# A change to a kernel

A Trainium2 kernel in raw Bass. Each change is traced through the code before it is run; then its result is given, and at the end why.

## The inputs

From the reference program:

~~~python
D_MODEL = 1024
BATCH = 1
SEQ = 512
DEPTH = 1
HEAD_DIM = 64
SB_HEADS = 8
SB_WIDTH = SB_HEADS * HEAD_DIM
RW_HEADS = 8
RW_WIDTH = RW_HEADS * HEAD_DIM
DECAY_LORA = 64
ICLR_LORA = 64
GATE_LORA = 160
N_BRANCHES = 2
SHIFT_WIDTH = 3 * RW_WIDTH + DECAY_LORA + ICLR_LORA + GATE_LORA
IN_COLS = 3 * SB_WIDTH + SHIFT_WIDTH + N_BRANCHES * D_MODEL
N_GROUPS = 4
EXPERTS_PER_GROUP = 8
N_EXPERTS = N_GROUPS * EXPERTS_PER_GROUP
TOP_K_IN_GROUP = 2
D_EXPERT = 512
Q_BLOCK = 128
NORM_EPS = 1e-6
GN_EPS = 64e-5
L2_EPS = 1e-12
kernel_name = 'hybrid_stickbreak_rwkv7_hmoe_block'
_drawn_inputs = setup_inputs
def setup_inputs(seed: int = 0) -> dict:
    key = jax.random.key(seed)
    ks = jax.random.split(key, 32)
    f32 = jnp.float32
    L = DEPTH
    def nrm(k, shape, scale):
        return jax.random.normal(k, shape, f32) * scale
    return {
        'x': nrm(ks[0], (BATCH, SEQ, D_MODEL), 1.0),
        'c': nrm(ks[1], (BATCH, D_MODEL), 1.0),
        'w_mod': nrm(ks[2], (L, D_MODEL, 6 * D_MODEL), 0.5 * D_MODEL ** -0.5),
        'b_mod': nrm(ks[3], (L, 6 * D_MODEL), 0.01),
        'norm_gains': 1.0 + nrm(ks[4], (L, 4, D_MODEL), 0.02),
        'w_in': nrm(ks[5], (L, D_MODEL, IN_COLS), D_MODEL ** -0.5),
        'gate_bias': nrm(ks[6], (L, N_BRANCHES * D_MODEL), 0.01),
        'shift_mu': jax.random.uniform(ks[7], (L, SHIFT_WIDTH), f32),
        'w0': nrm(ks[8], (L, RW_WIDTH), 0.5),
        'w_decay_up': nrm(ks[9], (L, DECAY_LORA, RW_WIDTH), 0.5 * DECAY_LORA ** -0.5),
        'a0': nrm(ks[10], (L, RW_WIDTH), 0.1),
        'w_iclr_up': nrm(ks[11], (L, ICLR_LORA, RW_WIDTH), ICLR_LORA ** -0.5),
        'w_gate_up': nrm(ks[12], (L, GATE_LORA, RW_WIDTH), GATE_LORA ** -0.5),
        'k_k': 0.85 + nrm(ks[13], (L, RW_WIDTH), 0.05),
        'k_a': 1.0 + nrm(ks[14], (L, RW_WIDTH), 0.05),
        'r_k': nrm(ks[15], (L, RW_HEADS, HEAD_DIM), 0.1),
        'lnx_w': 1.0 + nrm(ks[16], (L, RW_WIDTH), 0.02),
        'lnx_b': nrm(ks[17], (L, RW_WIDTH), 0.01),
        'w_o_sb': nrm(ks[18], (L, SB_WIDTH, D_MODEL), SB_WIDTH ** -0.5),
        'w_o_rw': nrm(ks[19], (L, RW_WIDTH, D_MODEL), RW_WIDTH ** -0.5),
        'w_out': nrm(ks[20], (L, D_MODEL, D_MODEL), D_MODEL ** -0.5),
        'w_group': nrm(ks[21], (L, D_MODEL, N_GROUPS), D_MODEL ** -0.5),
        'w_router': nrm(ks[22], (L, D_MODEL, N_EXPERTS), D_MODEL ** -0.5),
        'w_up1': nrm(ks[23], (L, N_EXPERTS, D_MODEL, D_EXPERT), D_MODEL ** -0.5),
        'w_up3': nrm(ks[24], (L, N_EXPERTS, D_MODEL, D_EXPERT), D_MODEL ** -0.5),
        'w_down': nrm(ks[25], (L, N_EXPERTS, D_EXPERT, D_MODEL), D_EXPERT ** -0.5),
    }
def setup_inputs(seed=0):
    import zlib
    import numpy as np
    out = dict(_drawn_inputs(seed))
    spreads = {}
    factors = {'gate_bias': 7.372, 'k_k': 4.407, 'lnx_w': 3.122, 'lnx_b': 8.0}
    for name, (base, spread) in spreads.items():
        noise = np.random.default_rng([zlib.crc32(name.encode()), seed]).standard_normal(out[name].shape)
        drawn = base * np.exp(spread * noise) if base else spread * noise
        out[name] = __import__('jax').numpy.asarray(drawn.astype(out[name].dtype))
    for name, factor in factors.items():
        out[name] = (out[name] * factor).astype(out[name].dtype)
    return out
~~~

## The kernel

This version passes the check below. Parts that the changes do not touch are left out, as marked.

~~~python
from contextlib import ExitStack
import numpy as np
import concourse.bass as bass
from concourse import mybir
F32 = mybir.dt.float32
F32R = mybir.dt.float32r
I32 = mybir.dt.int32
ALU = mybir.AluOpType
ACT = mybir.ActivationFunctionType
AX = mybir.AxisListType.X
P = 128
T = 512
D = 1024
KD = D // P
NT = T // P
W = 512
FT = W // P
HD = 64
# ... lines 19 to 21 left out
E = 32
EG = 8
NG = 4
CAP = 64
NSET = 3
LOOPED = 30
MAXO = 18
MAXB = LOOPED + MAXO + (E - LOOPED)
# ... lines 30 to 61 left out
def constants():
# ... lines 63 to 85 left out
    put("blk18", np.broadcast_to(LOOPED + np.arange(MAXO)[None, :], (P, MAXO)))
    put("dest", np.concatenate([p + P * np.arange(4)[None, :] + T * ch - NOWHERE for ch in range(2)], 1))
    put("half", p // 64)
    put("eps", np.broadcast_to(np.array([[1e-6, 64e-5, 1.0, 0.0]]), (P, 4)))
    return m
def build(nc, x, c, w_mod, b_mod, gains, w_in, gate_bias, shift_mu, w0, w_decay_up, a0, w_iclr_up, w_gate_up,
# ... lines 92 to 94 left out
    with ctx:
# ... lines 96 to 99 left out
        h2_dram = nc.dram_tensor("h2_rows", [T, D], F32, kind="Internal").ap()
        mod_dram = nc.dram_tensor("late_rows", [4, D], F32, kind="Internal").ap()
        ye_dram = nc.dram_tensor("choice_rows", [2 * T * 2, D // 2], F32, kind="Internal").ap()
        cst = sb("cst", [P, NCONST])
        par = sb("par", [P, NPAR])
        wr = sb("wr", [P, KD, NG + E])
        with (nc.sbuf_tensor("w_parts", [P, 2, 2, KD, P], F32R) as w_parts,
              nc.sbuf_tensor("between0", [P, 2 * 4096 + 3 * 2048], F32), nc.sbuf_tensor("h_upper", [P, KD, T], F32R) as h_hi,
              nc.sbuf_tensor("between1", [P, 2048], F32), nc.sbuf_tensor("h_lower", [P, KD, T], F32R) as h_lo):
# ... lines 109 to 112 left out
        arena = sb("arena", [P, 17, 2048])
        hT = arena[:, 15:17, :].rearrange("p a (k t) -> p (a k) t", t=T)
        tri_r = sb("tri_r", [P, 2, P], F32R)
        prow = sb("prow", [NROW, P])
        raw = sb("raw", [P, 2, T + 1])
        PC = sb("PC", [P, FT * NCH])
        ST = sb("ST", [P, 2, FT * HD])
        SDZ = sb("SDZ", [P, 2, FT * HD])
        SD, Zs = SDZ[:, 0, :], SDZ[:, 1, :]
        SAs = sb("SAs", [P, 2, FT * HD])
        rt = sb("rt", [P, 2048 // 4])
        routf = sb("routf", [P, 16])
        idx_i = sb("idx_i", [CAP, MAXB], I32)
        dst_i = sb("dst_i", [P, MAXB], I32)
        idx_now = sb("idx_now", [CAP, NSET], I32)
        dst_now = sb("dst_now", [P, NSET], I32)
        nblk_i = sb("nblk_i", [1, 24], I32)
        ps = ctx.enter_context(nc.psum_tensor("ps", [P, 8, 512], F32))
# ... lines 131 to 134 left out
        def V(name, i=None, n=1):
            a, w = PAR[name]
            return par[:, a:a + w] if i is None else par[:, a + i:a + i + n]
        def S(i, n=1):
# ... lines 139 to 168 left out
        silp = rt[:, 0:32 * KD].rearrange("p (k m) -> p k m", k=KD)
        acc_l = [raw[:, 0, 0:512], raw[:, 1, 0:512]] + [a[:, :, :].rearrange("p b n -> p (b n)") for a in (ST, SAs, SDZ)]
        acc_l += [rt[:, :], S(12, 1)[:, 1024:1536], S(12, 1)[:, 1536:2048]]
# ... lines 172 to 174 left out
        shift_wr = rt[:, 0:KD * (NG + E)].rearrange("p (k n) -> p k n", k=KD)
        shift_row = rt[:, 470:470 + NG + E]
        h2tok = S(5, 1).rearrange("p (b n) -> p b n", b=2)
        osb = raw[:, :, 1:T + 1]
        gates_rw = ring[:, 2, :].rearrange("p (k t) -> p k t", k=KD)
        gated = S(5, 1)[:, 0:1024].rearrange("p (b n) -> p b n", b=2)
        eset_up = [(ring[:, 0, :], ring[:, 1, :]), (S(8, 2), S(10, 2)), (S(0, 2), S(15, 2))]
        eset_down = [(ring[:, 2, 0:2048], ring[:, 2, 2048:4096]), (S(6, 1), S(7, 1)), (S(2, 1), S(5, 1))]
        hrow = [S(14, 1)[0:CAP, 0:D], S(14, 1)[0:CAP, D:2 * D], S(13, 1)[0:CAP, D:2 * D]]
# ... lines 184 to 191 stand in the diff
            q, o = k // 4, 512 * (k % 4)
            first, step = ((8, 2), (0, 15))[u - 1]
            return arena[:, first + q:first + q + step + 1:step, o:o + 512]
        row_out = raw[:, :, :].rearrange("p a n -> p (a n)")[:, 0:D]
        rsc = S(12, 1)
        selb = S(13, 1)[:, 0:2 * NT * MAXB].rearrange("p (c t b) -> p c t b", c=2, t=NT)
        ovb = S(13, 1)[:, 400:400 + MAXO * E].rearrange("p (m e) -> p m e", e=E)
        def rview(a, n, t):
# ... lines 200 to 206 stand in the diff
        prow_zero, rows_in, rows_turned = sem("prow_zero"), sem("rows_in"), sem("rows_turned")
        consts_in, params_in, lora_in, x_in = sem("consts_in"), sem("params_in"), sem("lora_in"), sem("x_in")
        ring_in = [sem(f"place{i}_in") for i in range(7)]
        dve_chunk = sem("dve_chunk")
        act_link, dve_link = sem("act_link"), sem("dve_link")
        acc_ready, modcol_done, modcol_ready = sem("acc_ready"), sem("modcol_done"), sem("modcol_ready")
        rstd0, xn_ready, xT_done, xT_even, xT_odd = sem("rstd0"), sem("xn_ready"), sem("xT_done"), sem("xT_even"), sem("xT_odd")
# ... lines 214 to 239 left out
        register_pass = sem("register_pass")
# ... lines 241 to 244 left out
        logit_done, gsum_ready, oh_ready, rank_done, sel_ready, idx_done, route_ready = (sem(n) for n in (
            "logit_done", "gsum_ready", "oh_ready", "rank_done", "sel_ready", "idx_done", "route_ready"))
# ... lines 247 to 249 left out
        hg_done, hg_ready, up_done, sil_ready, hid_ready, ht_done, ht_ready, down_done, yo_ready = (sem(n) for n in (
            "hg_done", "hg_ready", "up_done", "sil_ready", "hid_ready", "ht_done", "ht_ready", "down_done", "yo_ready"))
        hrow_in, yo_stored = [sem(f"hrow_in{u}") for u in range(NSET)], [sem(f"yo_stored{u}") for u in range(NSET)]
        UP_BANK, DOWN_BANK = (2, 3, 6), (4, 5, 7)
        selT_ready, none_stored = sem("selT_ready"), sem("none_stored")
        fin_first, fin_ss, fin_sum, fin_row, fin_rstd, first_ready, fin_ready = (sem(n) for n in (
            "fin_first", "fin_ss", "fin_sum", "fin_row", "fin_rstd", "first_ready", "fin_ready"))
        FIN_BANK = (6, 2, 0, 4)
# ... lines 258 to 284 left out
        before = {}
# ... lines 286 to 312 left out
        def load_expert(eng, u, m, e):
# ... lines 314 to 321 left out
            else:
                src = dn[:, bass.ds(e, 1), :, :].rearrange("p a k n -> p (a k) n")
# ... lines 324 to 334 left out
        def _(sp):
# ... lines 336 to 375 left out
            first = lambda i, m: esrc[i][:, bass.ds(2, 1), 2048 * m:2048 * m + 2048].rearrange("p a n -> p (a n)")
            first_down = dn[:, bass.ds(2, 1), :, :].rearrange("p a k n -> p (a k) n")
            sp.wait_ge(x1_ready, 2 * NT)
            for m in range(2):
                sp.dma_start(eset_up[2][0][:, 2048 * m:2048 * m + 2048], first(0, m)).then_inc(w_in_sem[2][m], 16)
# ... lines 381 to 384 left out
            for m in range(2):
                sp.dma_start(eset_up[2][1][:, 2048 * m:2048 * m + 2048], first(1, m)).then_inc(w_in_sem[2][m], 16)
            sp.dma_start(eset_down[2][1], first_down[:, 1, :]).then_inc(w_in_sem[2][2], 16)
            with sp.Fori(0, LOOPED // NSET - 1) as it:
                for u in range(NSET):
# ... lines 390 to 393 left out
                    sp.wait_ge(down_done, NSET * it + (u + 1))
# ... lines 395 to 397 left out
            with sp.If(n_over > 0):
                with sp.Fori(0, n_over) as it:
                    for u in range(NSET):
                        e = sp.value_load(nblk_i[0:1, bass.ds(NSET * it + 2 + u, 1)], min_val=0, max_val=E - 1)
                        sp.wait_ge(up_half, NSET * it + (LOOPED + u + 1 - NSET))
                        load_expert(sp, u, 0, e)
                        sp.wait_ge(up_done, NSET * it + (LOOPED + u + 1 - NSET))
                        load_expert(sp, u, 1, e)
                        sp.wait_ge(down_done, NSET * it + (LOOPED + u + 1 - NSET))
# ... lines 407 to 410 left out
            again = sp.value_load(nblk_i[0:1, 20:21], min_val=LOOPED // NSET - 1, max_val=(LOOPED + MAXO) // NSET - 1)
            for u in range(E - LOOPED):
                sp.wait_ge(up_half, NSET * again + (u + 1))
                sp.sem_inc(register_pass, 1)
                load_expert(sp, u, 0, LOOPED + u)
                sp.wait_ge(up_done, NSET * again + (u + 1))
                sp.sem_inc(register_pass, 1)
                load_expert(sp, u, 1, LOOPED + u)
# ... lines 419 to 427 stand in the diff
                    row = 2 * (T * ch + P * t)
                    sp.dma_start(fin[t][:, ch, :], ye_dram[row:row + 2 * P, :].rearrange("(p h) n -> p (h n)", h=2)).then_inc(ring_in[t], 16)
            for t in range(NT):
                sp.wait_ge(*((first_ready, t + 1) if t < NT - 1 else (fin_ready, 1)))
                sp.dma_start(out[0, P * t:P * t + P, :], fin[t][:, 1, :]).then_inc(out_stored, 16)
            sp.wait_ge(out_stored, 16 * NT)
        @block.gpsimd
        def _(pool):
# ... lines 436 to 468 left out
            nc.gpsimd.memset(none, 0.0).then_inc(hrow_zero, 1)
# ... lines 470 to 472 left out
            def gather_rows(u, index):
                nc.gpsimd.indirect_dma_start(
                    out=hrow[u], out_offset=None, in_=h2_dram, in_offset=bass.IndirectOffsetOnAxis(ap=index, axis=0),
                    bounds_check=T - 1, oob_is_err=False).then_inc(hrow_in[u], 16)
            def scatter_rows(u, index):
                nc.gpsimd.indirect_dma_start(
                    out=ye_dram, out_offset=bass.IndirectOffsetOnAxis(ap=index, axis=0), in_=yo[:, u, :], in_offset=None,
                    bounds_check=4 * T - 1, oob_is_err=False).then_inc(yo_stored[u], 16)
            for u in range(NSET):
                gather_rows(u, idx_i[:, u:u + 1])
            pool.wait_ge(route_ready, 1)
# ... lines 484 to 492 stand in the diff
                    nc.gpsimd.tensor_copy(idx_now[:, u:u + 1], idx_i[:, bass.ds(NSET * it + (NSET + u), 1)]).then_inc(idx_link, 1)
                    pool.wait_ge(idx_link, NSET * it + (u + 1))
                    pool.sem_inc(register_pass, 1)
                    gather_rows(u, idx_now[:, u:u + 1])
                    pool.wait_ge(yo_ready, NSET * it + (u + 1))
                    nc.gpsimd.tensor_copy(dst_now[:, u:u + 1], dst_i[:, bass.ds(NSET * it + u, 1)]).then_inc(dst_link, 1)
                    pool.wait_ge(dst_link, NSET * it + (u + 1))
                    pool.sem_inc(register_pass, 1)
                    scatter_rows(u, dst_now[:, u:u + 1])
            for u in range(E - LOOPED):
                pool.wait_ge(hg_done, NSET * again + (u + 1))
                pool.sem_inc(register_pass, 1)
                gather_rows(u, idx_i[:, LOOPED + MAXO + u:LOOPED + MAXO + u + 1])
            for u in range(NSET):
                pool.wait_ge(yo_ready, NSET * again + (u + 1))
                nc.gpsimd.tensor_copy(dst_now[:, u:u + 1], dst_i[:, bass.ds(NSET * again + u, 1)]).then_inc(dst_link, 1)
# ... lines 509 to 517 stand in the diff
        @block.scalar
        def _(act):
            links = [0]
            def link(ins):
                links[0] += 1
                ins.then_inc(act_link, 1)
                act.wait_ge(act_link, links[0])
# ... lines 525 to 549 left out
            for t in range(NT):
                link(A(xn[:, t, :], xin[:, t, :], ACT.Square, accum_out=V("ss", t)))
            link(A(V("ss", 0, 4), V("ss", 0, 4), ACT.Ln, scale=1.0 / D, bias=eps_rms))
            A(V("rs", 8, 4), V("ss", 0, 4), ACT.Exp, scale=-0.5).then_inc(rstd0, 1)
            act.wait_ge(mod_done, 1)
            def weight_upper(n):
# ... lines 556 to 559 left out
                A(w_parts[:, n % 2, 0, :, 0:w], chunk(name, KD)[:, :, a:a + w], ACT.Copy).then_inc(w_rounded, 1)
# ... lines 561 to 563 left out
            for k in range(KD):
# ... lines 565 to 570 left out
                A(h_hi[:, k, :], hT[:, k, :], ACT.Copy).then_inc(h_rounded, 1)
            g = 0
            def evac(dst, func, **kw):
                nonlocal g
                act.wait_ge(pa_done, g + 1)
                bank = ps[:, g % 6, 0:T]
# ... lines 577 to 580 left out
            for n in range(15):
                if n >= 2:
                    act.wait_ge(shifted, n - 1)
                evac(raw[0:32 if n == 2 else P, n % 2, 1:T + 1], ACT.Copy)
# ... lines 585 to 595 left out
            for f in range(FT):
                evac(S4(s_g)[:, f, :], ACT.Copy)
# ... lines 598 to 604 left out
            for f in range(FT):
                evac(S4(s_q)[:, f, :], ACT.Copy, scale=HD ** -0.5)
            for f in range(FT):
                evac(S4(s_ka)[:, f, :], ACT.Copy)
            act.wait_ge(tok_src, 1)
            for t in range(NT):
                evac(S4(s_va)[:, t, :], ACT.Copy)
            for n in range(0, 3 * NCH, 2):
# ... lines 613 to 616 left out
                A(dst[64:128, cc, :, :], src[:, :, 64:128], ACT.Copy).then_inc(tr_act, 1)
            act.wait_ge(lora_in, 16 * 5)
            A(tri_r[:, 0, :], K("ntri"), ACT.Copy)
            A(tri_r[:, 1, :], K("nones"), ACT.Copy).then_inc(lora_tri, 1)
# ... lines 621 to 629 left out
            def round_term(h):
                act.wait_ge(sp_masked, h + 1)
                A(sp_hi[h % 2], e_buf[h % 2], ACT.Copy).then_inc(sp_rounded, 1)
# ... lines 633 to 638 left out
            def values_out(p):
                act.wait_ge(av_all, 2 * p + 2)
                A(S4(s_q)[:, p, :], ps[:, 6, :], ACT.Copy).then_inc(ysb_ready, 1)
# ... lines 642 to 657 left out
            def w_out_of_psum(n):
# ... lines 659 to 663 left out
                A(by_parity(chk[s_W][:, n % FT]), ps[:, 0:2, 0:256].rearrange("p h (c t) -> p h c t", t=C),
                  ACT.Copy).then_inc(invw_evac, 1)
            def swap_halves(f):
                act.wait_ge(gram_evac, 3 * f + 1)
                turned = lambda i, a: by_parity(chk[i][a:a + HD, f])[:, 1 - f % 2]
                A(turned(s_XT, HD), turned(s_W, 0), ACT.Copy)
                A(turned(s_XT, 0), turned(s_W, HD), ACT.Copy).then_inc(invt_swap, 1)
            def output_evac(n):
# ... lines 672 to 674 left out
                A(osb[:, n % 2, :], ps[:, 2 + n % 2, :], ACT.Copy).then_inc(osb_evac, 1)
# ... lines 676 to 687 left out
            for b in range(4):
                act.wait_ge(hp_done, 2 * (b // 2) + 2)
                for f0 in range(2):
                    first = 4 * (b // 2) + (b + f0) % 2
                    A(tok[s_H][:, first:first + 3:2, f0::2, :],
                      ps[:, HP_BANK[b], :].rearrange("p (c f d) -> p c f d", c=2, f=FT)[:, :, f0::2, :],
                      ACT.Copy).then_inc(hp_evac, 1)
            act.wait_ge(modc_turned, 1)
            A(shift_row, ps[:, 3, P:P + NG + E], ACT.Copy)
            link(A(prow[0:32, :], ps[0:32, 3, 0:P], ACT.Copy))
# ... lines 698 to 701 left out
            for cc in range(NCH):
# ... lines 703 to 705 left out
                A(SAs[:, cc % 2, :].rearrange("p (g b v) -> p g b v", b=2, v=HD),
                  ps[:, 4:6, 256:384].rearrange("p b (g v) -> p g b v", v=HD), ACT.Copy).then_inc(sa_evac, 1)
                act.wait_ge(yc_done, cc + 1)
                for a in (0, HD):
                    A(S4(s_y)[a:a + HD, :, C * cc:C * cc + C],
                      ps[HD - a:2 * HD - a, 7 if cc % 2 else 0, 0:256].rearrange("p (f t) -> p f t", f=FT),
                      ACT.Copy).then_inc(yc_evac, 1)
# ... lines 713 to 717 left out
            for f in range(FT):
                act.wait_ge(yrw_mean, f + 1)
                A(S4(s_y2)[:, f, :], S4(s_y)[:, f, :], ACT.Square).then_inc(gn_sq, 1)
# ... lines 721 to 727 left out
            for t in range(NT):
                act.wait_ge(y_done, t + 1)
                link(A(squares[:, 0:512], ps[:, t, :], ACT.Square, accum_out=V("ss", t)))
                A(V("ss", t), V("ss", t), ACT.Identity, scale=1.0 / D, bias=eps_rms).then_inc(half_squared, 1)
            for t in range(NT):
                act.wait_ge(y_done, NT + t + 1)
                A(squares[:, 0:512], ps[:, 4 + t, :], ACT.Square, accum_out=V("ss", 4 + t)).then_inc(half_squared, 1)
                act.wait_ge(half_squared, NT + t + 1)
                link(A(V("ss", 4 + t), V("ss", 4 + t), ACT.Ln, scale=1.0 / D, bias=V("ss", t)))
                A(V("rs", 4 + t), V("ss", 4 + t), ACT.Exp, scale=-0.5).then_inc(rstd1, 1)
                act.wait_ge(x1_ready, 2 * t + 2)
                if t == NT - 1:
                    act.wait_ge(x1T_done, NT + 1)
                    A(hT[:, 0:4, P * t:P * t + P], ps[:, 2, :].rearrange("p (k t) -> p k t", k=4), ACT.Copy).then_inc(x1T_evac, 1)
                link(A(squares, x1[:, t, :], ACT.Square, accum_out=V("ss", 8 + t)))
                link(A(V("ss", 8 + t), V("ss", 8 + t), ACT.Ln, scale=1.0 / D, bias=eps_rms))
                A(V("rs", 8 + t), V("ss", 8 + t), ACT.Exp, scale=-0.5).then_inc(rstd2, 1)
                if t < NT - 1:
                    act.wait_ge(x1T_done, t + 1)
                    A(hT[:, :, P * t:P * t + P], psf[:, 1024 * (t % 2):1024 * (t % 2) + D].rearrange("p (k t) -> p k t", k=KD),
                      ACT.Copy).then_inc(x1T_evac, 1)
                act.wait_ge(rstd2, t + 1)
                if t >= 2:
                    act.wait_ge(h2_stored, 16 * t)
                link(A(h2tok[:, t % 2, :], x1[:, t, :], ACT.Copy, scale=V("rs", 8 + t)))
                act.dma_start(h2_dram[P * t:P * t + P, :], h2tok[:, t % 2, :]).then_inc(h2_stored, 16)
            act.wait_ge(oh_ready, 2)
            A(rt[:, 16:32], rt[:, 0:16], ACT.Exp)
# ... lines 756 to 763 stand in the diff
                A(sil, ps[:, UP_BANK[u], 0:256], ACT.Silu).then_inc(sil_ready, 1)
            def rows_out(u, blocks, stored):
                act.wait_ge(down_done, blocks)
                if stored is not None:
                    act.wait_ge(yo_stored[u], stored)
                A(yo[:, u, :], ps[:, DOWN_BANK[u], :], ACT.Copy).then_inc(yo_ready, 1)
            for u in range(NSET):
                silu_out(u, u + 1)
                rows_out(u, u + 1, None)
            with act.Fori(0, again) as it:
                for u in range(NSET):
# ... lines 775 to 797 stand in the diff
            links = [0]
            def link(ins):
                links[0] += 1
                ins.then_inc(dve_link, 1)
                dve.wait_ge(dve_link, links[0])
            TT, TS, STT, CP = (nc.vector.tensor_tensor, nc.vector.tensor_scalar, nc.vector.scalar_tensor_tensor,
# ... lines 804 to 811 left out
            def mod_rows_out(j):
                dve.wait_ge(mod_done, j + 1)
                CP(acc_e[:, j // 2, 512 * (j % 2):512 * (j % 2) + 512], ps[:, 5 + j % 2, :]).then_inc(acc_ready, 1)
            def modulation(acc, src_of, arrive, free, ready):
                arrive()
                for k in range(KD):
# ... lines 818 to 820 left out
                    else:
                        ins = STT(acc, w, V("silc", k), acc, ALU.mult, ALU.add)
# ... lines 823 to 833 left out
            for t in range(NT):
                TS(xn[:, t, :], xin[:, t, :], V("rs", 8 + t), None, ALU.mult).then_inc(xn_ready, 1)
# ... lines 836 to 838 left out
            CP(par[:, 0:NROW], ps[:, 7, P:P + NROW]).then_inc(par_ready, 1)
# ... lines 840 to 844 left out
            STT(V("A1"), V("A1"), 1.0, V("g0"), ALU.add, ALU.mult).then_inc(modcol_ready, 1)
# ... lines 846 to 859 left out
            for n, (m, dst, r_) in enumerate(order):
# ... lines 861 to 864 left out
                link(TT(dst, b[:, 0:T], b[:, 1:T + 1], ALU.subtract))
                STT(dst, dst, V("mu", m)[0:r_, :], b[:, 1:T + 1], ALU.mult, ALU.add).then_inc(shifted, 1)
# ... lines 867 to 890 left out
            link(STT(ARv[:, :, 0, :], P3(s_kk), -1.0, P3(s_sig), ALU.mult, ALU.mult))
# ... lines 892 to 913 left out
            for n in range(1, 3 * NCH, 2):
# ... lines 915 to 918 left out
                CP(dst[64:128, cc, :, :], src[:, :, 64:128]).then_inc(tr_dve, 1)
            dve.wait_ge(tr_done, 3 * NCH)
            for p in range(NH // 2):
                if p >= 1:
                    dve.wait_ge(av_all, 2 * p)
                for i in range(2):
                    dve.wait_ge(log_ready, 2 * p + i + 1)
                    STT(e_buf[i], z_of[i], 0.0, l_buf[i], ALU.max, ALU.add).then_inc(sp_ready, 1)
# ... lines 927 to 933 left out
            for j in range(NH):
                dve.wait_ge(lcol_done, j + 1)
                TT(own[:, j % 4], ps[:, LATE_BANK[j], :].rearrange("p (q n) -> p q n", q=4),
                   K("ident").rearrange("p (o n) -> p o n", o=1).broadcast_to((P, 4, P)), ALU.mult).then_inc(lcol_evac, 1)
# ... lines 938 to 986 left out
            for cc in range(NCH):
                if cc == 0:
                    dve.wait_ge(hp_evac, 8)
                    CP(Zs[:, :], tok[s_H][:, 0, :, :].rearrange("p f v -> p (f v)")).then_inc(zc_evac, 1)
# ... lines 991 to 995 left out
                if cc < NCH - 1:
                    if cc == 0:
                        dve.wait_ge(st_done, 1)
                        CP(ST[:, 1, :], ps[:, 6, 0:256]).then_inc(st_evac, 1)
# ... lines 1000 to 1006 left out
            for f in range(FT):
                dve.wait_ge(gn_sum, f + 1)
                STT(S4(s_y)[:, f, :], ps[:, GN_BANK[f], :], -1.0 / HD, S4(s_y)[:, f, :], ALU.mult, ALU.add).then_inc(yrw_mean, 1)
# ... lines 1010 to 1032 left out
            o1 = lambda a: a.rearrange("p (t o) -> p t o", o=1)
            R = rview
# ... lines 1035 to 1040 left out
            def choose(t0):
                t1 = t0 + 2
                of = lambda a: a[:, t0:t1]
                def first_max(vals, n, mx, oh_, tmp, idx):
# ... lines 1045 to 1047 left out
                    link(TT(of(oh_), io[:, :, 0:n].broadcast_to((P, 2, n)), bc(of(idx), n), ALU.is_equal))
                link(nc.vector.tensor_reduce(of(gmax), of(gl), AX, ALU.max))
                TT(of(rt[:, 0:16].rearrange("p (t n) -> p t n", t=NT)), of(gl), bc(of(gmax), NG), ALU.subtract)
                first_max(gl, NG, gmax, ohg, tmg, i_g)
                og = of(ohg).rearrange("p t (g o) -> p t g o", o=1).broadcast_to((P, 2, NG, EG))
# ... lines 1053 to 1057 left out
                first_max(ml, E, m1, oh1, tme, i1)
                link(STT(of(ml), of(oh1), -2 * BIG, of(ml), ALU.mult, ALU.add))
                link(nc.vector.tensor_reduce(of(m2), of(ml), AX, ALU.max))
                first_max(ml, E, m2, oh2, tme, i2)
                link(TT(of(o1(rt[:, 32:36])), of(m2), of(m1), ALU.subtract))
                TT(of(oh), of(oh1), of(oh2), ALU.add).then_inc(oh_ready, 1)
            for t in range(NT):
# ... lines 1065 to 1073 left out
                STT(x1[:, t, 512:1024], y_late[:, t, :], V("rs", 4 + t), x1[:, t, 512:1024], ALU.mult, ALU.add).then_inc(x1_ready, 1)
                STT(x1[:, t, 0:512], y, V("rs", 4 + t), x1[:, t, 0:512], ALU.mult, ALU.add).then_inc(x1_ready, 1)
            dve.wait_ge(x1T_done, NT)
            CP(hT[:, 4:KD, P * (NT - 1):P * NT], ps[:, 3, :].rearrange("p (k t) -> p k t", k=4)).then_inc(x1T_evac, 1)
# ... lines 1078 to 1081 left out
            turn = rt[:, 248:248 + 2 * NT]
            place = rt[:, 200 + 2 * NT * 5:200 + 2 * NT * 6]
            i12 = rt[:, 56:64]
            STT(turn.rearrange("p (c t) -> p c t", c=2), i_g.rearrange("p t o -> p o t").broadcast_to((P, 2, NT)), -float(EG),
                i12.rearrange("p (c t) -> p c t", c=2), ALU.mult, ALU.add)
            link(TS(place, i12, float(LOOPED), float(MAXO), ALU.is_ge, ALU.mult))
            link(TT(place, place, i12, ALU.add))
            dve.wait_ge(rank_done, 1)
            rk_all, cnt = ps[:, 4, 0:NT * E], ps[:, 4, NT * E:NT * E + E]
            nov, ends, base = rt[:, 104:136], rt[:, 136:168], rt[:, 168:200]
            cmp7 = R(944, 7 * E, 7)
            link(TT(cmp7, cnt.rearrange("p (o e) -> p o e", o=1).broadcast_to((P, 7, E)),
                    K("m64")[:, 1:8].rearrange("p (m o) -> p m o", o=1).broadcast_to((P, 7, E)), ALU.is_gt))
            link(nc.vector.tensor_reduce(nov.rearrange("p (e o) -> p e o", o=1), cmp7.rearrange("p m e -> p e m"), AX, ALU.add))
            link(nc.vector.tensor_tensor_scan(ends, K("ones")[:, 0:E], nov, float(LOOPED), ALU.mult, ALU.add))
            link(TT(base, ends, nov, ALU.subtract))
            N2 = 2 * NT
            oh12, tm12 = R(432, 256, N2), R(1680, 256, N2)
            rk_, bs_, q_, blk_, rr = (rt[:, 200 + N2 * a:200 + N2 * a + N2] for a in range(5))
            by_choice = lambda a: a.rearrange("p (c t) e -> p c (t e)", c=2)
            link(TT(by_choice(tm12), rk_all.rearrange("p (o n) -> p o n", o=1).broadcast_to((P, 2, NT * E)),
                    by_choice(oh12), ALU.mult))
            link(nc.vector.tensor_reduce(o1(rk_), tm12, AX, ALU.add))
            link(TT(tm12, oh12, base.rearrange("p (o e) -> p o e", o=1).broadcast_to((P, N2, E)), ALU.mult))
            link(nc.vector.tensor_reduce(o1(bs_), tm12, AX, ALU.add))
            c7 = R(944, 7 * N2, N2)
            link(TT(c7, o1(rk_).broadcast_to((P, N2, 7)),
                    K("m64")[:, 1:8].rearrange("p (o m) -> p o m", o=1).broadcast_to((P, N2, 7)), ALU.is_ge))
            link(nc.vector.tensor_reduce(o1(q_), c7, AX, ALU.add))
            link(STT(blk_, bs_, -1.0, q_, ALU.add, ALU.add))
            link(TT(blk_, blk_, place, ALU.subtract))
            link(STT(blk_, q_, 0.0, blk_, ALU.is_gt, ALU.mult))
            TT(blk_, blk_, place, ALU.add)
            link(STT(rk_, turn, 2.0, rk_, ALU.mult, ALU.add))
            link(STT(rr, q_, -float(CAP), rk_, ALU.mult, ALU.add))
            link(TS(turn, rr, float(CAP), -float(CAP), ALU.is_ge, ALU.mult))
            link(TT(rr, rr, turn, ALU.add))
            TT(R(1168, 512, N2), io[:, :, 0:CAP].broadcast_to((P, N2, CAP)), o1(rr).broadcast_to((P, N2, CAP)), ALU.is_equal)
            ohb = selb.rearrange("p c t b -> p (c t) b")
            for i in range(N2):
                TS(ohb[:, i, :], K("iota64")[:, 0:MAXB], blk_[:, i:i + 1], K("dest")[:, i:i + 1], ALU.is_equal, ALU.mult).then_inc(sel_ready, 1)
            dve.wait_ge(idx_done, 1)
            second, where = rt[:, 300:300 + MAXB], rt[:, 360:360 + MAXB]
            link(TS(where, ps[:, 3, 0:MAXB], float(NOWHERE), None, ALU.add))
            link(TS(second, where, float(T), -float(T), ALU.is_ge, ALU.mult))
            TT(idx_i[:, :], where[0:CAP], second[0:CAP], ALU.add).then_inc(idx_ready, 1)
            ov = ovb
            b18 = K("blk18")[0:1, :].rearrange("p (m o) -> p m o", o=1).broadcast_to((1, MAXO, E))
            link(TT(ov[0:1], ends[0:1].rearrange("p (o e) -> p o e", o=1).broadcast_to((1, MAXO, E)), b18, ALU.is_le))
            over_e = rt[0:1, 260:260 + MAXO]
            link(nc.vector.tensor_reduce(over_e.rearrange("p (m o) -> p m o", o=1), ov[0:1], AX, ALU.add))
            link(TS(over_e, over_e, float(E - 1), None, ALU.min))
            link(CP(nblk_i[0:1, 2:2 + MAXO], over_e))
            lt6 = rt[0:1, 280:280 + MAXO // NSET]
            link(TT(lt6, K("blk18")[0:1, 0:MAXO:NSET], ends[0:1, E - 1:E].broadcast_to((1, MAXO // NSET)), ALU.is_lt))
            link(nc.vector.tensor_reduce(rt[0:1, 288:289], lt6, AX, ALU.add))
            link(CP(nblk_i[0:1, 1:2], rt[0:1, 288:289]))
            link(TS(nblk_i[0:1, 0:1], rt[0:1, 288:289], float(LOOPED // NSET), None, ALU.add))
            TS(nblk_i[0:1, 20:21], rt[0:1, 288:289], float(LOOPED // NSET - 1), None, ALU.add).then_inc(route_ready, 1)
            TS(dst_i[:, :], where, 2.0, K("half"), ALU.mult, ALU.add).then_inc(dst_ready, 1)
            dve.wait_ge(gsum_ready, 1)
            gs = o1(rt[:, 64:68])
            link(nc.vector.tensor_reduce(gs, rt[:, 16:32].rearrange("p (t n) -> p t n", t=NT), AX, ALU.add))
# ... lines 1145 to 1154 stand in the diff
                dve.wait_ge(hg_done, count)
                for k in range(KD):
                    last = TS(hgT[:, k, :], ps[:, 0, CAP * k:CAP * k + CAP], V("A1", k), V("SH1", k), ALU.mult, ALU.add)
                last.then_inc(hg_ready, 1)
            def expert_dve(u, it):
                dve.wait_ge(sil_ready, NSET * it + (u + 1))
                TT(hid, sil, ps[:, UP_BANK[u], 256:512], ALU.mult).then_inc(hid_ready, 1)
# ... lines 1162 to 1167 stand in the diff
                    rows_turned_in(NSET * it + (u + 2))
            expert_dve(0, steps)
            rows_turned_in(NSET * steps + 2)
            expert_dve(1, steps)
            row2 = row_out.rearrange("p (h n) -> p h n", h=2)
            def two(a):
                return a.rearrange("p (h n) -> p h n", h=2)
# ... lines 1175 to 1188 stand in the diff
            TT(fin[3][:, 1, :], fin[3][:, 1, :], x1[:, 3, :], ALU.add).then_inc(fin_ready, 1)
        @block.tensor
        def _(pe):
            mm, tr = nc.tensor.matmul, nc.tensor.transpose
            ident = K("ident")
            pe.wait_ge(consts_in, 16)
            def mod_rows(j):
# ... lines 1196 to 1203 left out
            def mod_columns(j):
# ... lines 1205 to 1207 left out
                for k in range(KD):
                    last = mm(ps[h:h + 64, 7, 8 * (j // 2) + k:8 * (j // 2) + k + 1], a[:, k, :], K("ones")[:, 0:1], start=True,
                              stop=True, skip_group_check=True)
                return last
            def x_transpose_tile(k):
                for t in range(NT):
                    src = xn[:, t, :].rearrange("p (q k) -> p k q", k=KD)[:, k, :]
                    last = tr(ps[:, k % 7, P * t:P * t + P], src, ident)
# ... lines 1216 to 1218 left out
            tr(ps[:, 7, P:P + NROW], prow[:, :], ident[0:NROW, 0:NROW]).then_inc(rows_turned, 1)
# ... lines 1220 to 1332 left out
            def values(p):
                pe.wait_ge(gs_evac, 2 * p + 2)
                pe.wait_ge(att_masked, 2 * p + 2)
                for j in range(NT):
                    for a in (0, HD):
                        h = 2 * p + a // HD
                        last = mm(ps[a:a + HD, 6, P * j:T], S4(s_va)[:, j, HD * h:HD * h + HD],
                                  e_buf[h % 2][:, OFF[j]:OFF[j] + WID[j]], start=(j == 0), stop=(j == NT - 1),
                                  skip_group_check=True)
# ... lines 1342 to 1388 left out
            for f in range(FT):
                def products(src, o):
                    for cc in range(NCH):
                        for a in (0, HD):
                            last = mm(psf[a:a + HD, o + P * cc:o + P * cc + P], chk[src][a:a + HD, f, cc, :],
                                      AR[a:a + HD, f, cc, :, :].rearrange("p a t -> p (a t)"), start=True, stop=True,
                                      skip_group_check=True)
# ... lines 1396 to 1466 left out
            for k in range(KD):
                last = mm(ps[:, 3, P:P + NG + E], K("ones"), shift_wr[:, k, :], start=(k == 0), stop=(k == KD - 1),
                          skip_group_check=True)
# ... lines 1470 to 1549 left out
            def transposes_x1(t):
                if t:
                    pe.wait_ge(x1T_evac, t)
                for half in (1, 0):
                    pe.wait_ge(x1_ready, 2 * t + 2 - half)
                    for k in range(4 * half, 4 * half + 4):
                        last = tr(psf[:, 1024 * (t % 2) + P * k:1024 * (t % 2) + P * k + P], x1[:, t, P * k:P * k + P], ident)
                    if t == NT - 1 or half == 0:
                        last.then_inc(x1T_done, 1)
            def router_logits(t):
                pe.wait_ge(x1T_evac, t + 1 if t < NT - 1 else NT + 1)
                for k in range(KD):
                    last = mm(ps[:, 4 + t, 0:NG + E], hT[:, k, P * t:P * t + P], wr[:, k, :], start=(k == 0),
                              stop=(k == KD - 1), skip_group_check=True)
# ... lines 1564 to 1581 left out
            def idle_products(count):
                for _ in range(count):
                    mm(ps[:, 1, :], K("ones"), cst[:, 0:512], start=True, stop=True, skip_group_check=True)
# ... lines 1585 to 1590 left out
            def ranks(t0):
                pe.wait_ge(oh_ready, t0 // 2 + 1)
                mm(ps[:, 4, E * t0:E * (t0 + 2)], K("before"), oh[:, t0:t0 + 2, :], start=(t0 == 0), stop=False, skip_group_check=True)
                for q in (t0, t0 + 1):
                    last = mm(ps[:, 4, E * (q + 1):E * (NT + 1)].rearrange("p (t e) -> p t e", e=E), K("ones"),
                              oh[:, q:q + 1, :].broadcast_to((P, NT - q, E)), start=False, stop=(q == NT - 1), skip_group_check=True)
# ... lines 1597 to 1600 left out
            for ch in range(2):
                ohr = rview(1168 + 256 * ch, 256, 4)
                for t in range(NT):
                    pe.wait_ge(sel_ready, NT * ch + t + 1)
                    for hf in range(2):
                        last = mm(ps[64 * hf:64 * hf + 64, 3, 0:MAXB], ohr[:, t, :], selb[:, ch, t, :], start=(ch == 0 and t == 0),
                                  stop=(ch == 1 and t == NT - 1))
            last.then_inc(idx_done, 1)
            idle_products(2)
            def turn_rows(u, count):
                pe.wait_ge(hrow_in[u], count * 16)
                pe.sem_inc(register_pass, 1)
                hv = hrow[u].rearrange("p (q k) -> p k q", k=KD)
                for k in range(KD):
                    last = tr(ps[:, 0, CAP * k:CAP * k + CAP], hv[:, k, :], ident[0:CAP, 0:CAP])
                last.then_inc(hg_done, 1)
            def expert_up(u, it):
                pe.wait_ge(hg_ready, NSET * it + (u + 1))
                pe.wait_ge(w_in_sem[u][0], it * 32 + 32)
                for k in range(KD):
# ... lines 1621 to 1623 left out
                    for hf in range(2):
                        last = mm(ps[64 * hf:64 * hf + 64, UP_BANK[u], :].rearrange("p (m n) -> p m n", m=2), hgT[:, k, :],
                                  up_pair(u, k)[:, :, 256 * hf:256 * hf + 256], start=(k == 0), stop=(k == KD - 1))
                last.then_inc(up_done, 1)
            def expert_down(u, it):
                pe.wait_ge(hid_ready, NSET * it + (u + 1))
                for j in range(2):
                    last = tr(ps[:, 1, P * j:P * j + P], hid.rearrange("p (n j) -> p j n", j=2)[:, j, :], ident)
# ... lines 1632 to 1634 left out
                hv2 = hidT.rearrange("p (j h s) -> p j h s", j=2, h=2)
                for k in range(4):
                    wd = eset_down[u][k // 2].rearrange("p (k n) -> p k n", k=2)
                    for hf in range(2):
                        last = mm(ps[64 * hf:64 * hf + 64, DOWN_BANK[u], :], hv2[:, k % 2, k // 2, :],
                                  wd[:, k % 2, 512 * hf:512 * hf + 512], start=(k == 0), stop=(k == 3))
                last.then_inc(down_done, 1)
# ... lines 1642 to 1683 stand in the diff
def kernel(**inputs):
    import concourse.bacc as bacc
    from concourse.bass_utils import run_bass_kernel_spmd
    nc = bacc.Bacc("TRN2", target_bir_lowering=False, num_devices=1)
    arrays, args = {}, []
    for name in _INS:
        a = np.ascontiguousarray(inputs[name])
# ... lines 1691 to 1694 left out
    args.append(nc.dram_tensor("out_0", (1, T, D), F32, kind="ExternalOutput").ap())
# ... lines 1696 to 1698 left out
~~~

## The check

Each version is built for the chip and then run in the instruction-level simulator with its race detector on. The run must end, and the outputs must be finite and agree with the reference within bounds. A version can fail by a data race, a semaphore race, a deadlock, NaN or inf, wrong values, a read of memory that it has not written, or a refusal by the build. The simulator fills memory that was never written with NaN and refuses most reads of bytes that still belong to an earlier tile.

## Change 1, to the kernel above

~~~diff
--- before.py
+++ after.py
@@ -184,8 +184,11 @@
         hgT = S(12, 1)[:, 0:512].rearrange("p (k s) -> p k s", k=KD)
         yo = S(12, 1)[:, 512:2048].rearrange("p (b n) -> p b n", b=NSET)
         sil, hid, hidT = (S(13, 1)[:, 256 * i:256 * i + 256] for i in range(3))
+        ADDED_BY_DVE, SUMS_AT = (1, 3), {1: 4, 3: 6}
         def whole(t):
             return ps[:, FIN_BANK[t]:FIN_BANK[t] + 2, :]
+        def total(t):
+            return fin[t][:, 0, :].rearrange("p (h n) -> p h n", h=2) if t in ADDED_BY_DVE else whole(t)
         def up_pair(u, k):
             if u == 0:
                 return ring[:, 0:2, 512 * k:512 * k + 512]
@@ -200,7 +203,9 @@
             return rsc[:, a:a + n].rearrange("p (t n) -> p t n", t=t)
         fin = [S(i).rearrange("p (a n) -> p a n", a=2) for i in (0, 1, 15, 16)]
         fin_sq = S(2).rearrange("p (a n) -> p a n", a=2)
-        selw = SDZ[:, 0, :].rearrange("p (t s) -> p t s", t=NT)
+        selw = SDZ[:, :, :].rearrange("p b n -> p (b n)").rearrange("p (t e s) -> p t e s", t=NT, e=2)
+        last_rows = yo[:, 0:2, :]
+        scaled = SAs[:, :, :].rearrange("p b (t s) -> p (b t) s", t=NT)
         selT = SAs[:, :, :].rearrange("p b n -> p (b n)")
         none = ST[:, :, :].rearrange("p b n -> p (b n)")
         silp_ready, mod_done, wr_in = sem("silp_ready"), sem("mod_done"), sem("wr_in")
@@ -419,9 +424,9 @@
                 sp.wait_ge(down_done, NSET * again + (u + 1))
                 sp.sem_inc(register_pass, 1)
                 load_expert(sp, u, 2, LOOPED + u)
-            sp.wait_ge(none_stored, 16)
+            sp.wait_ge(none_stored, 16 * (E - LOOPED))
             for u in range(NSET):
-                sp.wait_ge(yo_stored[u], again * 16 + (32 if u == 0 else 16))
+                sp.wait_ge(yo_stored[u], again * 16 + 16)
                 sp.sem_inc(register_pass, 1)
             for t in range(NT):
                 for ch in range(2):
@@ -484,9 +489,10 @@
             again = pool.value_load(nblk_i[0:1, 20:21], min_val=LOOPED // NSET - 1, max_val=(LOOPED + MAXO) // NSET - 1)
             pool.wait_ge(dst_ready, 1)
             pool.wait_ge(hrow_zero, 2)
-            nc.gpsimd.indirect_dma_start(
-                out=ye_dram, out_offset=bass.IndirectOffsetOnAxis(ap=dst_i[:, MAXB - 1:MAXB], axis=0), in_=none, in_offset=None,
-                bounds_check=4 * T - 1, oob_is_err=False).then_inc(none_stored, 16)
+            for b in range(MAXB - (E - LOOPED), MAXB):
+                nc.gpsimd.indirect_dma_start(
+                    out=ye_dram, out_offset=bass.IndirectOffsetOnAxis(ap=dst_i[:, b:b + 1], axis=0), in_=none, in_offset=None,
+                    bounds_check=4 * T - 1, oob_is_err=False).then_inc(none_stored, 16)
             with pool.Fori(0, again) as it:
                 for u in range(NSET):
                     pool.wait_ge(hg_done, NSET * it + (u + 1))
@@ -509,9 +515,6 @@
                 pool.wait_ge(dst_link, NSET * again + (u + 1))
                 pool.sem_inc(register_pass, 1)
                 scatter_rows(u, dst_now[:, u:u + 1])
-            pool.wait_ge(yo_ready, NSET * again + (NSET + 1))
-            pool.sem_inc(register_pass, 1)
-            scatter_rows(0, dst_i[:, MAXB - 2:MAXB - 1])
             for t in range(NT - 1):
                 pool.wait_ge(fin_row, t + 1)
                 nc.gpsimd.tensor_tensor(fin[t][:, 1, :], fin[t][:, 1, :], x1[:, t, :], ALU.add).then_inc(first_ready, 1)
@@ -756,8 +759,6 @@
             A(rt[:, 36:40], rt[:, 32:36], ACT.Exp).then_inc(gsum_ready, 1)
             act.wait_ge(route_ready, 1)
             nc.scalar.preload_act_table_set("silu_and_others")
-            act.wait_ge(idx_done, 2)
-            A(selT, ps[:, 7, :], ACT.Copy).then_inc(selT_ready, 1)
             again = act.value_load(nblk_i[0:1, 20:21], min_val=LOOPED // NSET - 1, max_val=(LOOPED + MAXO) // NSET - 1)
             def silu_out(u, blocks):
                 act.wait_ge(up_done, blocks)
@@ -775,23 +776,31 @@
                     silu_out(u, NSET * it + (NSET + u + 1))
                     rows_out(u, NSET * it + (NSET + u + 1), it * 16 + 16)
             silu_out(0, NSET * again + (NSET + 1))
-            rows_out(0, NSET * again + (NSET + 1), again * 16 + 16)
+            act.wait_ge(idx_done, 2)
+            A(selT, ps[:, 6, :], ACT.Copy).then_inc(selT_ready, 1)
+            act.wait_ge(down_done, NSET * again + (NSET + 1))
+            for u in range(2):
+                act.wait_ge(yo_stored[u], again * 16 + 16)
+            act.sem_inc(register_pass, 1)
+            for hf in range(2):
+                A(last_rows[0:64, hf, :], ps[64 * hf:64 * hf + 64, DOWN_BANK[0], :], ACT.Copy).then_inc(yo_ready, 1)
             silu_out(1, NSET * again + (NSET + 2))
             nc.scalar.preload_act_table_set("natural_log_exp_and_others")
             def weigh_first(t):
                 act.wait_ge(ring_in[t], 16 * slot_of.count(t) + 32)
                 A(fin[t][:, 0, :], fin[t][:, 0, :], ACT.Copy, scale=routf[:, t:t + 1]).then_inc(fin_first, 1)
             def square_sum(t):
-                link(A(fin_sq[:, t % 2, :].rearrange("p (h n) -> p h n", h=2), whole(t), ACT.Square, accum_out=V("ss", 12 + t)))
+                link(A(fin_sq[:, t % 2, :].rearrange("p (h n) -> p h n", h=2), total(t), ACT.Square, accum_out=V("ss", 12 + t)))
                 link(A(V("ss", 12 + t), V("ss", 12 + t), ACT.Ln, scale=1.0 / D, bias=eps_rms))
                 A(V("rs", 12 + t), V("ss", 12 + t), ACT.Exp, scale=-0.5).then_inc(fin_rstd, 1)
             weigh_first(0)
-            rows_out(1, NSET * again + (NSET + 2), again * 16 + 16)
             weigh_first(1)
+            act.wait_ge(down_done, NSET * again + (NSET + 2))
+            A(last_rows[64:128, 0, :], ps[0:64, DOWN_BANK[1], :], ACT.Copy).then_inc(yo_ready, 1)
+            weigh_first(2)
+            weigh_first(3)
             for t in range(NT):
-                if t + 2 < NT:
-                    weigh_first(t + 2)
-                act.wait_ge(fin_sum, t + 1)
+                act.wait_ge(*((fin_ss, SUMS_AT[t]) if t in ADDED_BY_DVE else (fin_sum, t + 1)))
                 square_sum(t)
         @block.vector
         def _(dve):
@@ -1145,10 +1154,8 @@
             link(STT(rt[:, 68:72], rt[:, 36:40], 1.0, rt[:, 64:68], ALU.add, ALU.mult))
             link(nc.vector.reciprocal(routf[:, 0:4], rt[:, 68:72]))
             link(TT(routf[:, 4:8], routf[:, 0:4], rt[:, 36:40], ALU.mult))
-            wlast, ohl = rt[:, 420:420 + N2], R(1168, 512, N2)
-            link(STT(wlast, blk_, float(MAXB - 1), routf[:, 0:N2], ALU.is_equal, ALU.mult))
-            link(TT(ohl, ohl, o1(wlast).broadcast_to((P, N2, CAP)), ALU.mult))
-            TT(selw, ohl[:, 0:NT, :], ohl[:, NT:N2, :], ALU.add).then_inc(sel_ready, 1)
+            ohl = R(1168, 512, N2)
+            wlast = [rt[:, 420 + N2 * i:420 + N2 * i + N2] for i in range(2)]
             dve.wait_ge(route_ready, 1)
             steps = dve.value_load(nblk_i[0:1, 0:1], min_val=LOOPED // NSET, max_val=(LOOPED + MAXO) // NSET)
             def rows_turned_in(count):
@@ -1162,6 +1169,11 @@
                 dve.wait_ge(ht_done, NSET * it + (u + 1))
                 CP(hidT, ps[:, 1, 0:256]).then_inc(ht_ready, 1)
             rows_turned_in(1)
+            for i in range(2):
+                link(STT(wlast[i], blk_, float(MAXB - 2 + i), routf[:, 0:N2], ALU.is_equal, ALU.mult))
+                link(TT(scaled, ohl, o1(wlast[i]).broadcast_to((P, N2, CAP)), ALU.mult))
+                TT(selw[:, :, i, :], scaled[:, 0:NT, :], scaled[:, NT:N2, :], ALU.add).then_inc(sel_ready, 1)
+                dve.wait_ge(sel_ready, 2 * NT + 1 + i)
             with dve.Fori(0, steps) as it:
                 for u in range(NSET):
                     expert_dve(u, it)
@@ -1175,14 +1187,22 @@
             def combine(t):
                 dve.wait_ge(fin_first, t + 1)
                 STT(fin[t][:, 0, :], fin[t][:, 1, :], routf[:, 4 + t:5 + t], fin[t][:, 0, :], ALU.mult, ALU.add).then_inc(fin_ss, 1)
+            def add_last(t):
+                dve.wait_ge(fin_sum, t + 1)
+                TT(two(fin[t][:, 0, :]), two(fin[t][:, 0, :]), whole(t), ALU.add).then_inc(fin_ss, 1)
             def scaled_row(t):
                 dve.wait_ge(fin_rstd, t + 1)
-                return STT(two(fin[t][:, 1, :]), whole(t), V("rs", 12 + t), row2, ALU.mult, ALU.mult)
+                return STT(two(fin[t][:, 1, :]), total(t), V("rs", 12 + t), row2, ALU.mult, ALU.mult)
             combine(0)
             combine(1)
+            dve.wait_ge(down_done, NSET * steps + 2)
+            dve.sem_inc(register_pass, 1)
+            CP(last_rows[64:128, 1, :], ps[64:128, DOWN_BANK[1], :]).then_inc(yo_ready, 1)
             combine(2)
+            add_last(1)
+            combine(3)
             scaled_row(0).then_inc(fin_row, 1)
-            combine(3)
+            add_last(3)
             scaled_row(1).then_inc(fin_row, 1)
             scaled_row(2).then_inc(fin_row, 1)
             link(scaled_row(3))
@@ -1642,42 +1662,41 @@
             turn_rows(0, 1)
             pe.wait_ge(route_ready, 1)
             steps = pe.value_load(nblk_i[0:1, 0:1], min_val=LOOPED // NSET, max_val=(LOOPED + MAXO) // NSET)
-            pe.wait_ge(sel_ready, 2 * NT + 1)
-            for hf in range(2):
-                for t in range(NT):
-                    last = mm(ps[64 * hf:64 * hf + 64, 7, P * t:P * t + P], selw[:, t, :], ident, start=True, stop=True,
-                              skip_group_check=True)
-            last.then_inc(idx_done, 1)
             with pe.Fori(0, steps) as it:
                 for u in range(NSET):
                     expert_up(u, it)
                     turn_rows((u + 1) % NSET, it + (1 if u + 1 < NSET else 2))
                     expert_down(u, it)
+            pe.wait_ge(sel_ready, 2 * NT + 2)
+            for t in range(NT):
+                last = mm(ps[:, 6, P * t:P * t + P], selw[:, t, :, :].rearrange("p e s -> p (e s)"), ident, start=True, stop=True, skip_group_check=True)
+            last.then_inc(idx_done, 1)
             expert_up(0, steps)
             turn_rows(1, steps + 1)
             expert_down(0, steps)
             expert_up(1, steps)
             expert_down(1, steps)
             def add_first_choices(t):
-                pe.wait_ge(fin_ss, t + 1)
+                pe.wait_ge(fin_ss, {0: 1, 2: 3}[t])
                 for hf in range(2):
                     mm(ps[:, FIN_BANK[t] + hf, :], ident, fin[t][:, 0, 512 * hf:512 * hf + 512], start=True, stop=False,
                        skip_group_check=True)
-            def add_last_expert(t):
+            def add_last_experts(t, first):
                 for hf in range(2):
-                    last = mm(ps[:, FIN_BANK[t] + hf, :], selT[64 * hf:64 * hf + 64, P * t:P * t + P],
-                              yo[64 * hf:64 * hf + 64, 1, :], start=False, stop=True, skip_group_check=True)
+                    last = mm(ps[:, FIN_BANK[t] + hf, :], selT[:, P * t:P * t + P], last_rows[:, hf, :], start=first, stop=True,
+                              skip_group_check=True)
                 last.then_inc(fin_sum, 1)
             pe.wait_ge(selT_ready, 1)
-            pe.wait_ge(yo_ready, NSET * steps + 1)
+            pe.wait_ge(yo_ready, NSET * steps + 2)
             pe.sem_inc(register_pass, 1)
             add_first_choices(0)
-            pe.wait_ge(yo_ready, NSET * steps + 2)
+            pe.wait_ge(yo_ready, NSET * steps + 4)
             pe.sem_inc(register_pass, 1)
-            add_last_expert(0)
-            for t in range(1, NT):
-                add_first_choices(t)
-                add_last_expert(t)
+            add_last_experts(0, False)
+            add_last_experts(1, True)
+            add_first_choices(2)
+            add_last_experts(2, False)
+            add_last_experts(3, True)
 _INS = ['x', 'c', 'w_mod', 'b_mod', 'norm_gains', 'w_in', 'gate_bias', 'shift_mu', 'w0', 'w_decay_up', 'a0',
         'w_iclr_up', 'w_gate_up', 'k_k', 'k_a', 'r_k', 'lnx_w', 'lnx_b', 'w_o_sb', 'w_o_rw', 'w_out',
         'w_group', 'w_router', 'w_up1', 'w_up3', 'w_down']
~~~

### Trace

1. The hunks, in order.
   - Names: `ADDED_BY_DVE`, `SUMS_AT`, and `total(t)` (fin row 0 for t=1,3, else PSUM).
   - Views: `selw` becomes all of SDZ as (t e s). `last_rows` is `yo[:, 0:2]`. `scaled` lies on SAs.
   - SP: `none_stored` is awaited at 32, and every `yo_stored[u]` at `again*16+16`.
   - Pool: two zero scatters (b=48,49). The extra scatter of block 48 is removed.
   - ACT: `selT` comes from bank 6 after the loop. Three copies go into `last_rows`. All `weigh_first` calls come first, and the final waits change.
   - DVE: two `wlast`/`scaled`/`selw` rounds after `rows_turned_in(1)`. The tail gains a CP and `add_last(1)`, `add_last(3)`.
   - PE: the `selw` products move after the loop into bank 6. The final sums use K=128.

2. Block numbers. MAXB = 30+18+2 = 50. `place` gives experts 30 and 31 blocks 48 and 49. `float(MAXB - 2 + i)` matches 48, 49. The last looped block is 3*again+2, at most 3*15+2 = 47. Zero scatters on 48 and 49 therefore touch only rows of the last two experts, and `none_stored` totals 32, which is the awaited value. `yo_stored[u]` receives `again` scatters plus one: 16*again+16. The counts agree.

3. Does the moved read of `ohl` meet new data? `ohl` is S(12)[1168:1680]. `rows_turned_in(1)` writes S(12)[0:512], which is disjoint. `yo[:,1]` and `yo[:,2]` (1024:2048) overlap it, but ACT writes them only after `down_done` 2. That needs `hid_ready`, incremented by DVE after this block, whose `scaled` product is linked. `wlast` is rt[420:436], clear of `where`, which ends at 410, and of `blk_` at 224:232. Closed.

4. `scaled` is 8 by 64 = 512 floats, exactly SAs. Round 0 reads it for `selw`, then `dve.wait_ge(sel_ready, 9)` stands before round 1 overwrites it. Round 1 ends at 10. PE waits `sel_ready, 2 * NT + 2` = 10. ACT writes `selT` over SAs only after `idx_done` 2, which follows that wait. Closed.

5. Bank 6 as scratch. It is `UP_BANK[2]`. Its last readers are the ACT silu and DVE's `TT(hid, ...)` of u=2. `expert_down(2)` waits for `hid_ready` before the loop ends, so both reads are over. Products write [(e s), token] for each t at columns P*t, each with start and stop. ACT reads after `idx_done` 2 while PE uses banks 2, 0, 1, 4, 3, 5. PE returns to bank 6 only after `selT_ready`. No conflict.

6. Shapes of the last sums. `selT` has partition 64*e+s. `last_rows[0:64, hf]` comes from bank 4 partitions 64*hf.., and `last_rows[64:128, hf]` from bank 5 (ACT hf=0, DVE hf=1). Contraction over (e, s) gives expert 30 plus expert 31 for column half hf, as wanted. ACT reads bank 5 partitions 0:64 and DVE 64:128, which may coincide in time. The Trainium skill's PSUM page says different quadrants of one bank may be accessed together, so this is legal.

7. Can `yo_ready` be met by the wrong increment? The loop leaves NSET*steps, with steps = again+1. ACT adds two, later one more, and DVE adds one. PE waits +2, then +4. DVE's CP follows `combine(1)`, which waits `fin_first` 2, incremented by ACT after its first two copies. So +2 is met by ACT alone. The order of the third and fourth does not matter, because +4 needs all. The overwrite of `yo[:,1]` by DVE is ordered after ACT's wait on `yo_stored[1]` by the same chain. Closed.

8. Deadlock in the tail? DVE `fin_ss`: combine 0,1 give 1,2; combine(2) gives 3; add_last(1) gives 4; combine(3) gives 5; add_last(3) gives 6. `SUMS_AT` {1:4, 3:6} agrees. PE waits `fin_ss` 1 and 3. `fin_sum` runs 1 to 4 in t order. ACT finishes all four `weigh_first` calls before any sum wait. DVE's wait on `down_done` +2 needs `expert_down(1)`, whose silu and hid steps precede it. No cycle.

9. Same-engine dependences in the tail. `add_last(1)` reads `fin[1][:, 0, :]`, written by `combine(1)`. Is that completion proven? `add_last(1)` waits `fin_sum` 2. PE gave it after `yo_ready` +4, which includes the DVE CP issued after `combine(1)`. The VectorE queue is strict FIFO, and the kernel uses later completions the same way (`last.then_inc(hg_ready, 1)` covers eight writes). Covered.

10. The same question for t=3. `combine(3)` writes `fin[3][:, 0, :]` and increments `fin_ss` to 5. Then come `dve.wait_ge(fin_rstd, 1)`, `scaled_row(0)`, `dve.wait_ge(fin_sum, 4)`, and the TT that reads and rewrites `fin[3][:, 0, :]`. Who observed 5?
    - PE's `add_last_experts(3, True)` follows waits on `fin_ss` 1 and 3, `selT_ready` and `yo_ready` +4. None covers combine(3).
    - ACT's `square_sum(0)` waits only `fin_sum` 1, so `fin_rstd` 1 proves nothing.
    - The increment of `scaled_row(0)` on `fin_row` is not awaited by DVE.
    So no semaphore orders the write of `combine(3)` before the read in `add_last(3)`. The write-after-write on the same bytes is equally bare.

11. Does VectorE's queue close it? The Trainium skill's VectorE page says the DRAIN does not make a same-engine read-after-write safe. It also reports that one intervening DVE op removed the stale read on silicon, and `scaled_row(0)` is such an op. That is a measurement of values; the check uses a race detector over ordering. The kernel's own habit is a wait for such a pair: `link(scaled_row(3))` before the final TT, and `dve.wait_ge(sel_ready, 2 * NT + 1 + i)` in the new rounds. The suspicion stays open and leans to a race.

12. The later readers are sound. `scaled_row(1)` waits `fin_rstd` 2, which ACT gives after `fin_ss` 4. `scaled_row(3)` waits `fin_rstd` 4, after `fin_ss` 6. `whole(2)` is read after `fin_sum` 3. `add_last` has one PSUM and one SBUF input, which is legal, with equal [P,2,512] shapes.

13. Weighing. Counts, banks, block arithmetic and data layout all agree, so wrong values and deadlock are unlikely. The single gap is `combine(3)` to `add_last(3)` on `fin[3][:, 0, :]`, present on every schedule as a missing wait. The forecast is a data race reported there. The remaining doubt is whether the detector accepts queue order with an instruction between.

Verdict before the run: it fails with a data race (chance of passing: 30 in 100).

### Result

The version failed with a data race.

~~~text
RaceCondition: Single-core race (core 0)
READ(arena) without proper synchronization with prior op WRITE(arena) which is DVE instruction #826, but this READ is only synchronized with DVE instructions through #824.
Prior Instruction I-2561 : DVE TensorScalarPtr wait:S[fin_first]>=4 out=[dt.float32@arena_set+32768:[[34816, 128], [1, 1024]]] in=[dt.float32@arena_set+33792:[[34816, 128], [1, 1024]], dt.float32@routf_set+7:[[16, 128], [1, 1]], dt.float32@arena_set+32768:[[34816, 128], [1, 1024]]] op0=AluOpType.mult reverse0=False op1=AluOpType.add reverse1=False apply_transpose=False is_tensor_scalar_addr=False is_scalar_tensor_tensor=True is_tensor_tensor_scan=False negate_second_output=False  update:S[fin_ss]++1
Current Instruction I-2565 : DVE TensorTensor wait:S[fin_sum]>=4 out=[dt.float32@arena_set+32768:[[34816, 128], [1, 1024]]] in=[dt.float32@arena_set+32768:[[34816, 128], [1, 1024]], dt.float32@ps_set+2048:[[4096, 128], [1, 1024]]] op=AluOpType.add  update:S[fin_ss]++1
~~~

## Trying a fix

Step 10 found it: #826, I-2561, is `combine(3)`, and I-2565 is the TT of `add_last(3)`; PE's wait `fin_ss` 3 proves only through #824. To cure it, let DVE itself observe increment 5, the one `combine(3)` makes, before `add_last(3)`. The pair for t=1 is covered by step 9.

~~~diff
--- before.py
+++ after.py
@@ -1203,4 +1203,5 @@
             combine(3)
             scaled_row(0).then_inc(fin_row, 1)
+            dve.wait_ge(fin_ss, 5)
             add_last(3)
             scaled_row(1).then_inc(fin_row, 1)
~~~

The fifth `fin_ss` increment comes from `combine(3)` itself, so the wait orders both the read and the rewrite of `fin[3][:, 0, :]`. The sixth comes only from `add_last(3)`, after the wait, so it cannot race with it, and all five counted increments precede it on DVE, so no deadlock arises. The later readers already wait for `fin_rstd`. A second fault, hidden until now in the last rows or in left-out lines, is the main risk. Chance of passing: 88 in 100.

The patched version passed the check.

The run confirms that awaiting `fin_ss` 5 satisfies the check, with no second fault behind it; the patched version was not run on a chip. The patch cures the fault for the check and keeps the whole change. It gives up only DVE's freedom to start `add_last(3)` before `combine(3)` is seen complete. The forecast's "The later readers already wait for `fin_rstd`" leaves out ACT's `square_sum(3)`, which waits for `fin_ss` 6.

## Why change 1 failed

The deciding rule comes from the message: a DVE read needs a synchronised order to the earlier DVE write, and queue order does not count, even with `scaled_row(0)` between the two.

Before the change PE read this buffer, after `pe.wait_ge(fin_ss, t + 1)`, and after `combine(t)` DVE did not read it back: `scaled_row(t)` took the sum from PSUM, after PE and ACT had finished with it.

On the chip no harm to the result follows by the code and the pages (not run): `scaled_row(0)` is the intervening DVE op of step 11.

On a chip. Only the checker objects to this; by the code and the pages no harm to the result on a chip follows (not run).

The trace in hindsight. The forecast was right, by the real cause. Step 10 decided it, by asking who had observed value 5. The recount bears out 50 blocks, `none_stored` 32, `sel_ready` 10, `fin_ss` 1 to 6 and `scaled` at 512 floats. The result settles the doubt left in steps 11 and 13: the detector does not accept VectorE's queue order between a write and a later read of the same bytes, even with an instruction between. Step 9's cover for t=1 stands: the message names only t=3, and the patched version passed with no wait added for t=1.

To carry over. When a sum moves from PE to DVE, and DVE then reads what it wrote itself, trace each wait before the read back to the count that the write raises, or to the completion of a later DVE instruction; a wait on another engine helps only if that engine saw one of these, as PE saw the CP's `yo_ready` for t=1.
